# A change to a kernel

A Trainium2 kernel in raw Bass. Each change is traced through the code before it is run; then its result is given, and at the end why.

## The inputs

From the reference program:

~~~python
D_MODEL = 1024
BATCH = 1
SEQ = 512
DEPTH = 2
DEC_BATCH = 1
DEC_SEQ = 256
PAST_LEN = 128
N_MIXERS = 2
N_A = (DEPTH + 1) // 2
N_B = DEPTH // 2
CHUNK = 64
EPS = 1e-6
MLSTM_HEADS = 4
MLSTM_QK = D_MODEL // 2
MLSTM_V = D_MODEL
MLSTM_DK = MLSTM_QK // MLSTM_HEADS
MLSTM_DV = MLSTM_V // MLSTM_HEADS
MLSTM_IN = 2 * MLSTM_QK + 2 * MLSTM_V + 4 * MLSTM_HEADS
M_INIT = -1e30
GLA_HEADS = 4
GLA_K = D_MODEL // 2
GLA_V = D_MODEL
GLA_DK = GLA_K // GLA_HEADS
GLA_DV = GLA_V // GLA_HEADS
GLA_RANK = 16
GLA_TAU = 16.0
GLA_IN = 2 * GLA_K + 2 * GLA_V + 2 * GLA_RANK
D_FF = ((8 * D_MODEL // 3 + 255) // 256) * 256
kernel_name = "bidir_mlstm_gla_hybrid_encoder"
_drawn_inputs = setup_inputs
def setup_inputs(seed: int = 0) -> dict:
    key = jax.random.key(seed)
    ks = jax.random.split(key, 20)
    f32 = jnp.float32
    nrm = lambda k, s, sc: jax.random.normal(k, s, f32) * sc
    gate_offset = jnp.repeat(jnp.array([0.0, 3.0, 0.0, 3.0], f32), MLSTM_HEADS)
    return {
        "x_prompt": nrm(ks[0], (BATCH, SEQ, D_MODEL), 1.0),
        "x_sample": nrm(ks[1], (DEC_BATCH, DEC_SEQ, D_MODEL), 1.0),
        "norm_mix_g": 1.0 + nrm(ks[2], (DEPTH, D_MODEL), 0.02),
        "norm_ffn_g": 1.0 + nrm(ks[3], (DEPTH, D_MODEL), 0.02),
        "norm_final_g": 1.0 + nrm(ks[4], (D_MODEL,), 0.02),
        "mlstm_w_in": nrm(ks[5], (N_A, D_MODEL, MLSTM_IN), D_MODEL ** -0.5),
        "mlstm_b_gate": gate_offset + nrm(ks[6], (N_A, 4 * MLSTM_HEADS), 0.1),
        "mlstm_head_g": 1.0 + nrm(ks[7], (N_A, MLSTM_V), 0.02),
        "mlstm_w_out": nrm(ks[8], (N_A, MLSTM_V, D_MODEL), MLSTM_V ** -0.5),
        "gla_w_in": nrm(ks[9], (N_B, D_MODEL, GLA_IN), D_MODEL ** -0.5),
        "gla_w_a2": nrm(ks[10], (N_B, 2, GLA_RANK, GLA_K), GLA_RANK ** -0.5),
        "gla_b_a": nrm(ks[11], (N_B, 2, GLA_K), 0.1),
        "gla_head_g": 1.0 + nrm(ks[12], (N_B, GLA_V), 0.02),
        "gla_w_out": nrm(ks[13], (N_B, GLA_V, D_MODEL), GLA_V ** -0.5),
        "ffn_w_gu": nrm(ks[14], (DEPTH, D_MODEL, 2 * D_FF), D_MODEL ** -0.5),
        "ffn_w_down": nrm(ks[15], (DEPTH, D_FF, D_MODEL), D_FF ** -0.5),
    }
def setup_inputs(seed=0):
    import zlib
    import numpy as np
    out = dict(_drawn_inputs(seed))
    spreads = {}
    factors = {'norm_ffn_g': 2.774,
     'norm_final_g': 2.872,
     'mlstm_head_g': 3.997,
     'gla_b_a': 2.954,
     'gla_head_g': 6.312}
    for name, (base, spread) in spreads.items():
        noise = np.random.default_rng([zlib.crc32(name.encode()), seed]).standard_normal(out[name].shape)
        drawn = base * np.exp(spread * noise) if base else spread * noise
        out[name] = __import__('jax').numpy.asarray(drawn.astype(out[name].dtype))
    for name, factor in factors.items():
        out[name] = (out[name] * factor).astype(out[name].dtype)
    return out
~~~

## The kernel

This version passes the check below. Parts that the changes do not touch are left out, as marked.

~~~python
from contextlib import ExitStack
import concourse.bass as bass
from concourse import mybir
F32 = mybir.dt.float32
F32R = mybir.dt.float32r
ALU = mybir.AluOpType
ACT = mybir.ActivationFunctionType
P = 128
SEQS = (512, 256)
T = sum(SEQS)
HT = T // 2
TT = T // P
D = 1024
KC = D // P
# ... lines 15 to 19 left out
W = 256
EPS = 1e-6
M_INIT = -1e30
# ... lines 23 to 29 stand in the diff
PDN = tuple(p + nb // 2 for p, nb in zip(PGU, BLOCKS))
# ... lines 31 to 36 stand in the diff
X_ACT = (4, 5)
X_TAKEN = {i: n + 1 for n, i in enumerate(i for i in range(2 * KC) if i not in X_ACT)}
NORM_S = (0, 32, 48, 80)
Y_S = (16, 64)
FIRST_T = (0, 0, 0, 0, 4, 4)
LAST_T = (3, 3, 3, 3, 5, 5)
# ... lines 43 to 45 left out
GATE_BANK = 4
# ... lines 47 to 60 left out
def offsets():
    out, at = {}, [0, 0]
# ... lines 63 to 69 left out
def build(nc, x_prompt, x_sample, norm_mix_g, norm_ffn_g, norm_final_g,
# ... lines 71 to 77 left out
    with ExitStack() as ctx:
# ... lines 79 to 99 left out
        raw, w_hi, w_lo = zip(slot_0, slot_1)
# ... lines 101 to 104 left out
        ht = sb("ht", [P, 4, HT])
# ... lines 106 to 113 left out
        sq_sum = sb("sq_sum", [P, 2, HT])
# ... lines 115 to 139 left out
        h_hi = sb("h_hi", [P, KC, T], F32R)
        h_lo = sb("h_lo", [P, KC, T], F32R)
# ... lines 142 to 149 left out
        HR = -(-HV // 4) * 4
        with ExitStack() as r:
            xs = sb("xs", [P, TT, D], F32, r)
        with ExitStack() as r:
            y_parts = sb("y_parts", [P, NH, HR], F32R, r)
        qkv = sb("qkv", [P, NH, HR])
        with ExitStack() as r:
# ... lines 157 to 164 left out
            with ExitStack() as r2:
                sg = sb("sg", [P, 4, HT], F32, r2)
                at = sb("at", [P, 4, HT], F32, r2)
                w_a2_raw = sb("w_a2_raw", [96, 2, QK], F32, r2)
        o_gate = sb("o_gate", [P, KC, T])
        bank = [ctx.enter_context(nc.psum_tensor(f"bank{i}", [P, 512], F32)) for i in range(8)]
        halves = [slice(0, HT), slice(HT, T)]
# ... lines 172 to 189 left out
        def h_chunk(c, half):
            return qkv[:, c // 2, (2 + c % 2) * T:(3 + c % 2) * T][:, halves[half]]
        def t_parts(n):
            def row(r):
                return y_parts[:, r, 0:2 * T].rearrange("p (a t) -> p a t", a=4)
# ... lines 195 to 201 stand in the diff
        x_loaded = [sem(f"x_loaded{t}") for t in range(TT)]
        vec_loaded, bias_loaded, a2_loaded = sem("vec_loaded"), sem("bias_loaded"), sem("a2_loaded")
        gate_w_loaded = sem("gate_w_loaded")
# ... lines 205 to 210 left out
        w_hi_ready, w_lo_ready = sem("w_hi_ready"), sem("w_lo_ready")
        mm_done = [sem(f"mm_done{s}") for s in range(2)]
        taken = [sem(f"taken{s}") for s in range(2)]
# ... lines 214 to 216 left out
        sq_mul, sq_acc = sem("sq_mul"), sem("sq_acc")
        ss_done, ln_done, rstd_done = sem("ss_done"), sem("ln_done"), sem("rstd_done")
        ht_ready, hi_ready, lo_ready = sem("ht_ready"), sem("hi_ready"), sem("lo_ready")
# ... lines 220 to 224 left out
        a_hi_done, a_ready = sem("a_hi_done"), sem("a_ready")
# ... lines 226 to 242 left out
        op_sum, op_hi, op_lo, p_done = sem("op_sum"), sem("op_hi"), sem("op_lo"), sem("p_done")
        p_copied, c_read, s_act, at_done = sem("p_copied"), sem("c_read"), sem("s_act"), sem("at_done")
        group_sq, t_sum, t_hi, t_lo = sem("group_sq"), sem("t_sum"), sem("t_hi"), sem("t_lo")
# ... lines 246 to 248 left out
        def _(sp):
            def load_x(t):
                src = x_prompt[0, t * P:(t + 1) * P, :] if t < 4 else x_sample[0, (t - 4) * P:(t - 3) * P, :]
# ... lines 252 to 341 left out
        def _(pe):
            def mm(out, lhsT, rhs, start, stop):
                return nc.tensor.matmul(out, lhsT, rhs, start=start, stop=stop)
            def side_by_side(groups, parts, half, kdim, before=None, k_from=0, k_end=True):
# ... lines 346 to 355 left out
                        last = mm(out, wl(k), r0, False, end)
                        if end:
                            lasts.append(last)
# ... lines 359 to 365 stand in the diff
            def of_tile(s, g):
                cs = slice(g % 2 * P, (g % 2 + 1) * P)
                return bank[4 * s + g][:, 0:HT], lambda k: w_hi[s][:, k, cs], lambda k: w_lo[s][:, k, cs]
            def tile_group(s, g, parts, kdim, before=None):
                last, = side_by_side([of_tile(s, g)], parts, g // 2, kdim, before)
                last.then_inc(mm_done[s], 1)
            def tile_seq(q, s, parts, kdim, before=(None,) * 4, hook=None):
                hook = hook or {}
                tile_begin(q, s)
                for g in range(4):
                    tile_group(s, g, parts, kdim, before[g])
                    if g in hook:
                        hook[g]()
            def sum_squares(e, half):
                pe.wait_ge(sq_acc, 16 * e - 2 + 2 * half)
# ... lines 381 to 385 left out
            def fast_tile(q, s, sp, L=None):
# ... lines 387 to 398 left out
                pe.wait_ge(taken[s], 4 * q)
                pe.wait_ge(op_lo, 6 * u + 1)
                product(0, 0, *h_parts(0, 0)).then_inc(p_done, 1)
                if L is not None:
                    pe.wait_ge(t_lo, 4 * L + 1)
                pe.wait_ge(op_lo, 6 * u + 2)
                product(1, 1, *t_parts(2)).then_inc(p_done, 1)
                if L is not None:
                    pe.wait_ge(t_lo, 4 * L + 2)
                pe.wait_ge(op_lo, 6 * u + 3)
                product(2, 2, *t_parts(3)).then_inc(p_done, 1)
# ... lines 410 to 421 stand in the diff
                pe.wait_ge(c_read, 6 * u + 2)
                product(6, 2, *h_parts(1, 1)).then_inc(mm_done[s], 4)
# ... lines 424 to 721 left out
            for L in range(2):
# ... lines 723 to 811 left out
                def first_sum(q, e):
                    pe.wait_ge(taken[0], 4 * (q + 1))
                    sum_squares(e, 0)
                tile_seq(q + 1, 0, y_of, KC)
                tile_seq(q + 1, 1, y_of, KC, hook={2: lambda: first_sum(q + 1, e + 1)})
                for b, nb in enumerate(BLOCKS):
                    n_pairs = nb // 2
                    start = 0
                    if b == 0:
                        q = q0 + PGU[0]
                        for half in range(2):
                            for s in range(2):
                                if half == 0:
                                    tile_begin(q, s)
                                gs = (2 * half, 2 * half + 1)
                                if s == 0:
                                    for last in side_by_side([of_tile(0, g) for g in gs], h_of, half, KC,
# ... lines 829 to 863 stand in the diff
                    pe.wait_ge(last_sq, 1)
                for t in range(3 * half, 3 * half + 3):
                    ts = slice((t - 3 * half) * P, (t - 3 * half + 1) * P)
                    out = bank[0 if half == 0 else 5][:, t:t + 1]
                    last = mm(out, sq_sum[:, half, ts], ones[:, 0:1], True, half == 0)
# ... lines 869 to 871 left out
            pe.wait_ge(taken[0], 8 * PAIRS)
            token_sums(0)
            for n in range(2 * TT):
                t, hf = divmod(n, 2)
                pe.wait_ge(fin_scaled, 12 + t // 3 * 2 + 2 if hf else 12)
                if n == 3:
                    pe.wait_ge(taken[1], 8 * PAIRS)
# ... lines 879 to 886 left out
        def _(act):
            def split(q, s, wait=True, nb=KC):
                act.wait_ge(raw_loaded[s], 16 * (q + 1))
                if wait:
                    act.wait_ge(mm_done[s], 4 * q)
                nc.scalar.copy(w_hi[s][:, 0:nb, :], raw[s][:, 0:nb, :]).then_inc(w_hi_ready, 1)
# ... lines 893 to 897 left out
            def take_gate(L, u):
                h, g = divmod(u, 4)
                src = take(PAIRS * L + PO + h // 2, h % 2, g, GATE_BANK)
# ... lines 901 to 906 left out
            def high(s, out, src=None):
                act.wait_ge(ht_ready, s + 1)
                nc.scalar.copy(out, ht[:, s % 4, :] if src is None else src).then_inc(hi_ready, 1)
            def fast_high(q, s, u, j, after_plain=False):
                if j == 0:
                    act.wait_ge(raw_loaded[s], 16 * (q + 1))
                if after_plain:
                    act.wait_ge(mm_done[j // 4], 4 * q)
                elif j < 6:
                    act.wait_ge(p_done, 6 * (u - 1) + j + 1)
                else:
                    act.wait_ge(mm_done[1 - s], 4 * q + 4 * s)
                if j == 1:
                    act.wait_ge(op_sum, 4 * u + 3)
# ... lines 921 to 927 stand in the diff
                    plain = nb is not None and s == 1
                    if u:
                        act.wait_ge(c_read, 6 * u - 3)
                    act.wait_ge(p_done, 6 * u + 1)
                    nc.scalar.copy(u_tmp[:, 0, :], bank[4 * s][:, 0:HT]).then_inc(p_copied, 1)
                    if not plain:
                        fast_high(nq, ns, u + 1, 0)
                        fast_high(nq, ns, u + 1, 1)
                        fast_high(nq, ns, u + 1, 2)
# ... lines 937 to 961 stand in the diff
                act.wait_ge(t_sum, 4 * L + (4 if n == 4 else 3))
# ... lines 963 to 983 stand in the diff
                act.wait_ge(ss_done, 2 * e + half + 1)
                nc.scalar.activation(rstd[:, half, :], bank[3 * half if e else 7][:, 0:HT], ACT.Ln,
# ... lines 986 to 988 left out
            def norm_high(e, half, chunks=range(KC)):
                for c in chunks:
                    high(NORM_S[e] + 8 * half + c, h_hi[:, c, halves[half]],
                         h_chunk(c, half) if e % 2 else None)
            def squares(q, e, ns):
                for n in ns:
                    i, s, g = n // 8, n // 4 % 2, n % 4
                    c = 4 * i + 2 * s + g % 2
                    act.wait_ge(taken[s], 4 * (q + i) + g + 1)
                    src = xT[:, c, halves[g // 2]]
                    if c == 0:
# ... lines 1000 to 1014 stand in the diff
            def y_high(L, h, g):
                high(Y_S[L] + 4 * h + g, y_hi[2 * h + g % 2][:, halves[g // 2]])
            def take(q, s, g, b=None):
                act.wait_ge(mm_done[s], 4 * q + (g + 1))
                return bank[4 * s + g if b is None else b][:, 0:HT]
# ... lines 1020 to 1240 left out
            for L in range(2):
                q0 = PAIRS * L
                for kind in range(2):
                    q = q0 + kind
                    for s in range(2):
                        for g in range(4):
                            h = 2 * s + g % 2
                            src = take(q, s, g)
# ... lines 1249 to 1290 left out
                split(q0 + POUT + 1, 1)
                split(q0 + PGU[0], 0)
                norm(2 * L + 1, q0 + PGU[0])
                for b, nb in enumerate(BLOCKS):
                    n_pairs = nb // 2
# ... lines 1296 to 1302 stand in the diff
                        src = gate_raw[:, :, :].rearrange("p k (b r) -> p k b r", b=1)
                        dst = g_hi[:, :, :].rearrange("p k (b r) -> p k b r", b=4)[:, :, 0:3, :]
                        nc.scalar.copy(dst, src.to_broadcast([P, KC, 3, 2 * RANK])).then_inc(gw_hi, 1)
                    if L == 0 and b == 1:
                        act.wait_ge(a2_loaded, 16 * 6)
                        act.wait_ge(gw_lo, 3)
                        nc.scalar.copy(w_a2[:, :, :], w_a2_raw[:, :, :]).then_inc(a2_split, 1)
# ... lines 1310 to 1316 stand in the diff
                        log_exp_table()
                        squares(q, 2 * L + 2, range(0, 4))
                        split(q + 1, 0, nb=nb)
                        squares(q, 2 * L + 2, range(4, 8))
# ... lines 1321 to 1345 left out
        def _(dve):
            V = nc.vector
            def split(q, s, nb=KC):
                dve.wait_ge(w_hi_ready, 2 * q + s + 1)
                V.tensor_tensor(w_lo[s][:, 0:nb, :], raw[s][:, 0:nb, :], w_hi[s][:, 0:nb, :].bitcast(F32),
                                ALU.subtract).then_inc(w_lo_ready, 1)
# ... lines 1352 to 1358 left out
            def fast_sums(q, s, u, e=None):
                if e is not None:
                    dve.wait_ge(ss_done, 2 * e + 2)
                dve.wait_ge(raw_loaded[s], 16 * (q + 1))
                if u:
                    dve.wait_ge(op_lo, 6 * u - 3)
                    dve.wait_ge(op_sum, 4 * u)
                V.tensor_tensor(s_tmp[:, 0, :, :], w_block(s, 0, 0), w_block(s, 1, 0), ALU.subtract).then_inc(op_sum, 1)
                dve.wait_ge(op_sum, 4 * u + 1)
                V.tensor_tensor(w_block(s, 1, 0), w_block(s, 1, 0), w_block(s, 1, 1), ALU.add).then_inc(op_sum, 1)
                dve.wait_ge(op_sum, 4 * u + 2)
                V.tensor_tensor(s_tmp[:, 1, :, :], w_block(s, 1, 0), w_block(s, 0, 0), ALU.subtract).then_inc(op_sum, 1)
            def fast_low(q, s, u, j):
                if j < 6:
                    dve.wait_ge(op_hi, 6 * u + j + 1)
                else:
                    dve.wait_ge(w_hi_ready, 2 * q + s + 1)
                V.tensor_tensor(unit(w_lo, j), w_source(s, j), unit(w_hi, j).bitcast(F32), ALU.subtract
                                ).then_inc(op_lo if j < 6 else w_lo_ready, 1)
                if j == 0:
                    dve.wait_ge(op_sum, 4 * u + 3)
# ... lines 1380 to 1386 stand in the diff
                    plain = nb is not None and s == 1
                    dst = at if s else sg
                    p1, v, u1, u2 = u_tmp[:, 0, :], u_tmp[:, 1, :], rstd[:, 0, :], rstd[:, 1, :]
                    out = [bank[4 * s + b][:, 0:HT] for b in range(4)]
                    def times(n, g):
                        dve.wait_ge(s_act, 4 * sp + n)
                        V.tensor_tensor(at[:, g, :], at[:, g, :], sg[:, g, :], ALU.mult).then_inc(at_done, 1)
# ... lines 1394 to 1396 left out
                    dve.wait_ge(p_done, 6 * u + 2)
                    dve.wait_ge(p_copied, u + 1)
                    if u:
                        dve.wait_ge(taken[1 - s], 4 * q + 4 * s)
                    V.tensor_tensor(u1, p1, out[1], ALU.add).then_inc(c_read, 1)
                    if not plain:
                        fast_low(nq, ns, u + 1, 1)
                    dve.wait_ge(p_done, 6 * u + 3)
                    dve.wait_ge(c_read, 6 * u + 1)
                    V.tensor_tensor(u2, u1, out[2], ALU.add).then_inc(c_read, 1)
                    if not plain:
                        fast_low(nq, ns, u + 1, 2)
                    dve.wait_ge(p_done, 6 * u + 4)
                    if s == 0:
                        dve.wait_ge(taken[1], 4 * q)
                        if sp:
                            dve.wait_ge(at_done, 4 * sp)
                    else:
                        dve.wait_ge(a_ready, 4 * f + 4)
                    V.tensor_tensor(dst[:, 0, :], p1, out[3], ALU.add).then_inc(c_read, 1)
                    if not plain:
                        fast_low(nq, ns, u + 1, 3)
# ... lines 1419 to 1424 stand in the diff
                    V.tensor_tensor(dst[:, 3, :], u2, out[0], ALU.add).then_inc(c_read, 1)
                    if not plain:
                        fast_low(nq, ns, u + 1, 4)
# ... lines 1428 to 1435 stand in the diff
                        fast_low(nq, ns, u + 1, 5)
# ... lines 1437 to 1442 stand in the diff
                    if not plain:
                        fast_low(nq, ns, u + 1, 6)
                    if s == 1:
# ... lines 1446 to 1451 stand in the diff
                hi, lo = [p.rearrange("p (h c) t -> p h c t", h=2) for p in t_parts(n)]
                V.tensor_tensor(lo, t_source(n), hi.bitcast(F32), ALU.subtract).then_inc(t_lo, 1)
            def first_pair(L, q, f, e):
                def times(g):
                    dve.wait_ge(mm_done[1], 4 * q + (g + 1))
# ... lines 1457 to 1486 stand in the diff
                    s = NORM_S[e] + 8 * half + c
                    if e % 2:
                        V.scalar_tensor_tensor(out=h_chunk(c, half), in0=xT[:, c, halves[half]],
                                               scalar=gain[e][:, c:c + 1], in1=rstd[:, half, :], op0=ALU.mult,
                                               op1=ALU.mult).then_inc(ht_ready, 1)
                        continue
                    ring(s)
                    V.scalar_tensor_tensor(out=ht[:, s % 4, :], in0=xT[:, c, halves[half]], scalar=gain[e][:, c:c + 1],
                                           in1=rstd[:, half, :], op0=ALU.mult, op1=ALU.mult).then_inc(ht_ready, 1)
            def add_residual(q, s, g, c):
                dve.wait_ge(mm_done[s], 4 * q + (g + 1))
                dve.wait_ge(taken[s], 4 * q + g)
                hs = halves[g // 2]
                if isinstance(c, int):
                    x, src = xT[:, c, hs], bank[4 * s + g][:, 0:HT]
                else:
                    x = xT[:, bass.ds(c, 1), hs]
                    src = bank[4 * s + g][:, 0:HT].rearrange("p (a n) -> p a n", a=1)
                V.tensor_tensor(x, x, src, ALU.add).then_inc(taken[s], 1)
# ... lines 1506 to 1514 left out
            def mlstm():
                row = (lambda d, h: 32 * d + h)
                def weights(h, k, piece):
# ... lines 1518 to 1522 left out
                    first = FIRST_T[j] * P
                    src = bank[j][:, t0 - first:t0 - first + w] if j < 4 else \
# ... lines 1525 to 1783 left out
            for L in range(2):
# ... lines 1785 to 1851 left out
                def last_pair(q, c, e, back=False):
                    if back:
# ... lines 1854 to 1870 stand in the diff
                                        ALU.mult).then_inc(fin_scaled, 1)
                    for g in range(4):
                        add_residual(q, 0, g, 4 + g % 2)
                    dve.wait_ge(taken[0], 4 * q + 4)
                    for half in range(2):
                        for c in range(6):
                            scaled(c, half)
                    for g in range(4):
# ... lines 1879 to 1885 stand in the diff
                        add_residual(q, 0, g, c + g % 2)
# ... lines 1887 to 1895 stand in the diff
                        add_residual(q, 1, g, c + (2 + g % 2))
# ... lines 1897 to 1904 stand in the diff
                    n_pairs = nb // 2
                    f0 = FFP * L + sum(BLOCKS[:b]) // 2
# ... lines 1907 to 1913 stand in the diff
                        hi = g_hi[:, :, :].rearrange("p k (b r) -> p k b r", b=4)[:, :, 0:3, :]
                        lo = g_lo[:, :, :].rearrange("p k (b r) -> p k b r", b=4)[:, :, 0:3, :]
                        V.tensor_tensor(lo, src.to_broadcast([P, KC, 3, 2 * RANK]), hi.bitcast(F32), ALU.subtract
                                        ).then_inc(gw_lo, 1)
                    if L == 0 and b == 1:
# ... lines 1919 to 1927 stand in the diff
                        else:
                            final_pair(q0 + PDN[b] + 1)
# ... lines 1930 to 1942 left out
        def _(pool):
            G = nc.gpsimd
            sq_steps = [1]
            def square(src, first, half, n):
# ... lines 1947 to 1949 left out
                pool.wait_ge(sq_acc, n)
                G.tensor_tensor(sq_new[:, :], src, src, ALU.mult).then_inc(sq_mul, 1)
                sq_steps[0] += 1
                pool.wait_ge(sq_mul, sq_steps[0])
                G.tensor_tensor(sq_sum[:, half, :], sq_sum[:, half, :], sq_new[:, :], ALU.add).then_inc(sq_acc, 1)
            def low(s, out, hi, src=None):
                pool.wait_ge(hi_ready, s + 1)
                G.tensor_tensor(out, ht[:, s % 4, :] if src is None else src, hi.bitcast(F32), ALU.subtract).then_inc(lo_ready, 1)
            def norm_low(e, half, chunks=range(KC)):
                for c in chunks:
                    low(NORM_S[e] + 8 * half + c, h_lo[:, c, halves[half]], h_hi[:, c, halves[half]],
                        h_chunk(c, half) if e % 2 else None)
            def y_low(L, h, g):
# ... lines 1963 to 1985 stand in the diff
                G.affine_select(out=ap, in_=ap, pattern=pat, compare_op=ALU.is_ge, fill=0.0, base=0,
                                channel_multiplier=-sign).then_inc(done, 1)
# ... lines 1988 to 2037 left out
            G.memset(gate_bias[:, :], 0.0).then_inc(consts, 1)
            G.memset(den[:, :], 0.0).then_inc(a_ready, 4)
            G.memset(g_cols[:, :], 0.0)
            G.memset(g_hi[:, :, :].bitcast(mybir.dt.uint32), 0)
            G.memset(g_lo[:, :, :].bitcast(mybir.dt.uint32), 0).then_inc(gw_zero, 1)
            pool.wait_ge(lo_ready, 1)
            norm_low(0, 0, range(1, KC))
            norm_low(0, 1)
            for L in range(2):
                q0 = PAIRS * L
                (gla if L else mlstm)()
                squares(q0 + POUT, 2 * L + 1)
# ... lines 2050 to 2068 stand in the diff
                        G.memset(w_a2_raw[:, :, :], 0.0).then_inc(a2_zero, 1)
                squares(q0 + PDN[-1], 2 * L + 2)
_INS = ["x_prompt", "x_sample", "norm_mix_g", "norm_ffn_g", "norm_final_g", "mlstm_w_in", "mlstm_b_gate",
# ... lines 2072 to 2089 left out
~~~

## The check

Each version is built for the chip and then run in the instruction-level simulator with its race detector on. The run must end, and the outputs must be finite and agree with the reference within bounds. A version can fail by a data race, a semaphore race, a deadlock, NaN or inf, wrong values, a read of memory that it has not written, or a refusal by the build. The simulator fills memory that was never written with NaN and refuses most reads of bytes that still belong to an earlier tile. The race detector takes semaphore waits and drains, with what follows from them, as order. Queue order serves between TensorE's matmuls and transposes, except in the row-tile case below; on another engine it does not order a compute instruction's write after an earlier compute instruction's read, whatever the distance. It also counts as data races, when nothing orders them, two engines on one PSUM bank and 32-partition quadrant, reads included; two matmuls from different row tiles of one tiling mode into one bank and quadrant; and two Pool instructions in which different Q7 cores both read or both write the same 16 partitions, the cores being counted from each operand's start partition. A wait on an engine's compute instruction covers its earlier compute instructions. Most reads of SBUF or PSUM bytes last written under another tensor's name are refused, padding included.

## Change 1, to the kernel above

~~~diff
--- before.py
+++ after.py
@@ -23,7 +23,7 @@
 GLA_TAU = 16.0
 RANK = 16
 PIVOT = P // 2 - 1
-BLOCKS = (4, 2, 4, 4, 4, 4)
+BLOCKS = (2, 4, 4, 4, 4, 4)
 PAIRS = 8 + sum(BLOCKS) // 2 + 2 * len(BLOCKS)
 PQ, PK, PVAL, PO, POUT = 0, 1, 2, 4, 6
 PGU = tuple(8 + sum(BLOCKS[:b]) // 2 + 2 * b for b in range(len(BLOCKS)))
@@ -31,6 +31,7 @@
 FFP = sum(BLOCKS) // 2
 FAST = tuple(sum(BLOCKS[:b]) // 2 - 1 for b in range(len(BLOCKS)))
 ORDER = (0, 3, 1, 2)
+GROUP_SQ = (0, 0, 1, 15, 16)
 SEEN = tuple(ORDER.index(g) + 1 for g in range(4))
 X_BANK = (2, 3, 5, 6, 0, 1, 3, 2, 5, 6, 3, 2, 5, 6, 3, 2)
 X_REUSE = {6: 1, 7: 0, 8: 2, 9: 3, 10: 6, 11: 7, 12: 8, 13: 9, 14: 10, 15: 11}
@@ -195,7 +196,9 @@
             return ((row(0), row(1)), (row(2), row(3)),
                     (t3_hi[:, :, :], t3_lo[:, :, :]),
                     (h_hi[:, 0:4, halves[1]], h_lo[:, 0:4, halves[1]]))[n - 1]
-        def a_part(part, k):
+        def a_part(part, k, b):
+            if b == 0:
+                return y_parts[:, part, k * T:(k + 1) * T]
             return y_parts[:, 2 * (k // 2) + part, (2 + k % 2) * T:(3 + k % 2) * T]
         def t_source(n):
             return (h_block(0, 0), h_block(1, 1), h_block(0, 1), h_block(1, 0))[n - 1]
@@ -359,7 +362,8 @@
                 return lasts
             h_of = (lambda k: h_hi[:, k, :]), (lambda k: h_lo[:, k, :])
             y_of = (lambda k: y_hi[k]), (lambda k: y_lo[k])
-            a_of = (lambda k: a_part(0, k)), (lambda k: a_part(1, k))
+            def a_of(b):
+                return (lambda k: a_part(0, k, b)), (lambda k: a_part(1, k, b))
             def tile_begin(q, s):
                 pe.wait_ge(w_lo_ready, 2 * q + s + 1)
                 pe.wait_ge(taken[s], 4 * q)
@@ -410,12 +414,10 @@
                 pe.wait_ge(op_lo, 6 * u + 4)
                 product(3, 3, *h_parts(1, 0)).then_inc(p_done, 1)
                 if L is not None:
-                    pe.wait_ge(t_lo, 4 * L + 3)
+                    pe.wait_ge(t_lo, 4 * L + 4)
                 pe.wait_ge(op_lo, 6 * u + 5)
                 pe.wait_ge(c_read, 6 * u + 1)
                 product(4, 0, *t_parts(1)).then_inc(p_done, 1)
-                if L is not None:
-                    pe.wait_ge(t_lo, 4 * L + 4)
                 pe.wait_ge(op_lo, 6 * u + 6)
                 product(5, 1, *t_parts(4)).then_inc(p_done, 1)
                 pe.wait_ge(w_lo_ready, 2 * q + s + 1)
@@ -829,35 +831,38 @@
                                                              parts_of(e + 1, half)):
                                         last.then_inc(mm_done[0], 1)
                                 else:
-                                    tile_group(1, gs[0], h_of, KC)
                                     if half == 0:
                                         sum_squares(e + 1, 1)
+                                    tile_group(1, gs[0], h_of, KC)
                                     tile_group(1, gs[1], h_of, KC)
+                        start = 1
+                    if b == 1:
                         for s in range(2):
-                            fast_tile(q + 1, s, 10 * L, L)
-                        start = 2
+                            fast_tile(q0 + PGU[1], s, 10 * L, L)
+                        start = 1
                     for i in range(start, n_pairs):
                         for s in range(2):
                             fast_tile(i + q0 + PGU[b], s, i + (10 * L + FAST[b]))
                     f0 = 4 * (FFP * L + sum(BLOCKS[:b]) // 2) + 4
                     def a_before(half):
                         def before(k):
-                            pe.wait_ge(a_ready, f0 + 4 * (k // 2) + SEEN[2 * half + k % 2])
+                            g = 2 * half + k % 2
+                            pe.wait_ge(a_ready, f0 + 4 * (k // 2) + (SEEN[g] if b else g + 1))
                         return before
                     q = q0 + PDN[b]
                     if b + 1 < len(BLOCKS):
                         with pe.Fori(0, 2) as i:
                             pe.wait_ge(a_ready, f0 + 4 * n_pairs - 3)
-                            tile_seq(i + q, 0, a_of, nb, (a_before(0), None, a_before(1), None))
-                            tile_seq(i + q, 1, a_of, nb)
+                            tile_seq(i + q, 0, a_of(b), nb, (a_before(0), None, a_before(1), None))
+                            tile_seq(i + q, 1, a_of(b), nb)
                     else:
-                        tile_seq(q, 0, a_of, nb, (a_before(0), None, a_before(1), None))
-                        tile_seq(q, 1, a_of, nb)
-                        tile_seq(q + 1, 0, a_of, nb)
+                        tile_seq(q, 0, a_of(b), nb, (a_before(0), None, a_before(1), None))
+                        tile_seq(q, 1, a_of(b), nb)
+                        tile_seq(q + 1, 0, a_of(b), nb)
                         if L == 0:
-                            tile_seq(q + 1, 1, a_of, nb, hook={2: lambda: first_sum(q + 1, e + 2)})
+                            tile_seq(q + 1, 1, a_of(b), nb, hook={2: lambda: first_sum(q + 1, e + 2)})
                         else:
-                            tile_seq(q + 1, 1, a_of, nb)
+                            tile_seq(q + 1, 1, a_of(b), nb)
             def token_sums(half):
                 pe.wait_ge(sq_acc, 62 + half)
                 if half == 1:
@@ -921,7 +926,10 @@
                 if j == 6:
                     act.wait_ge(op_sum, 4 * u + 4)
                 nc.scalar.copy(unit(w_hi, j), w_source(s, j)).then_inc(op_hi if j < 6 else w_hi_ready, 1)
-            def fast_pair(q, sp, nb):
+            def a_high(g, done, at_least, b, i):
+                act.wait_ge(done, at_least)
+                nc.scalar.copy(a_part(0, 2 * i + g % 2, b)[:, halves[g // 2]], at[:, g, :]).then_inc(a_hi_done, 1)
+            def fast_pair(q, sp, nb, b, i):
                 for s in range(2):
                     u = 2 * sp + s
                     nq, ns = (q, 1) if s == 0 else (q + 1, 0)
@@ -937,25 +945,35 @@
                     if s == 0:
                         act.wait_ge(c_read, 6 * u + 3)
                         nc.scalar.activation(sg[:, 0, :], sg[:, 0, :], ACT.Silu).then_inc(s_act, 1)
+                    if plain:
+                        act.wait_ge(p_done, 6 * u + 2)
+                        split(q + 1, 0, nb=nb)
+                    else:
+                        fast_high(nq, ns, u + 1, 3)
+                    if s == 1:
+                        a_high(0, at_done, 4 * sp + 1, b, i)
                     if not plain:
-                        fast_high(nq, ns, u + 1, 3)
                         fast_high(nq, ns, u + 1, 4)
                     if s == 0:
                         act.wait_ge(c_read, 6 * u + 5)
                         nc.scalar.activation(sg[:, 3, :], sg[:, 3, :], ACT.Silu).then_inc(s_act, 1)
+                    else:
+                        a_high(3, at_done, 4 * sp + 2, b, i)
                     if not plain:
                         fast_high(nq, ns, u + 1, 5)
                     if s == 0:
                         act.wait_ge(c_read, 6 * u + 6)
                         nc.scalar.activation(sg[:, 1, :], sg[:, 1, :], ACT.Silu).then_inc(s_act, 1)
+                    else:
+                        a_high(1, at_done, 4 * sp + 3, b, i)
                     if not plain:
                         fast_high(nq, ns, u + 1, 6)
                     if s == 0:
                         act.wait_ge(taken[0], 4 * q + 4)
                         nc.scalar.activation(sg[:, 2, :], sg[:, 2, :], ACT.Silu).then_inc(s_act, 1)
+                    else:
+                        a_high(2, at_done, 4 * sp + 4, b, i)
                     if plain:
-                        act.wait_ge(p_done, 6 * u + 2)
-                        split(q + 1, 0, nb=nb)
                         act.wait_ge(p_done, 6 * u + 6)
                         split(q + 1, 1, nb=nb)
             def t_high(L, n):
@@ -963,21 +981,30 @@
                 dst = t_parts(n)[0].rearrange("p (h c) t -> p h c t", h=2)
                 nc.scalar.copy(dst, t_source(n)).then_inc(t_hi, 1)
             def first_pair(L, q):
-                u = 20 * L
-                for g in range(4):
+                def gate(g):
                     act.wait_ge(taken[1], 4 * q + (g - 3))
                     src = take(q, 0, g)
                     nc.scalar.activation(sg[:, g, :], src, ACT.Silu).then_inc(taken[0], 1)
-                    if g == 1:
-                        for n in (2, 3, 1):
-                            t_high(L, n)
+                gate(0)
+                gate(1)
+                for g in range(2):
+                    a_high(g, taken[1], 4 * q + g + 1, 0, 0)
+                gate(2)
+                gate(3)
+                split(q + 1, 0, nb=BLOCKS[0])
+                t_high(L, 2)
+                t_high(L, 3)
+                for g in range(2, 4):
+                    a_high(g, taken[1], 4 * q + g + 1, 0, 0)
+                split(q + 1, 1, nb=BLOCKS[0])
+                t_high(L, 4)
+            def first_operands(L, q):
+                u = 20 * L
                 for j in range(5):
-                    fast_high(q + 1, 0, u, j, True)
-                act.wait_ge(mm_done[0], 4 * q + 4)
-                act.wait_ge(mm_done[1], 4 * q + 4)
-                t_high(L, 4)
-                fast_high(q + 1, 0, u, 5, True)
-                fast_high(q + 1, 0, u, 6, True)
+                    fast_high(q, 0, u, j, True)
+                t_high(L, 1)
+                fast_high(q, 0, u, 5, True)
+                fast_high(q, 0, u, 6, True)
             def log_exp_table():
                 nc.scalar.preload_act_table_set("natural_log_exp_and_others")
             def norm_rstd(e, half):
@@ -1000,15 +1027,15 @@
                         act.wait_ge(ss_done, 2 * (e - 1) + g // 2 + 1)
                         nc.scalar.activation(sq_sum[:, g // 2, :], src, ACT.Square).then_inc(sq_acc, 1)
                         continue
-                    if n >= 5:
+                    if n >= 5 and e % 2 == 0:
                         act.wait_ge(sq_acc, 16 * (e - 1) + max(n - 3, 3))
                     nc.scalar.activation(sg[:, n % 4, :], src, ACT.Square).then_inc(group_sq, 1)
             def norm(e, q):
                 log_exp_table()
                 norm_rstd(e, 0)
-                norm_high(e, 0)
-                if e == 2:
-                    squares(q - 2, 2, (15,))
+                norm_high(e, 0, range(4))
+                squares(q - 2, e, (15,))
+                norm_high(e, 0, range(4, KC))
                 split(q, 1)
                 norm_rstd(e, 1)
                 norm_high(e, 1)
@@ -1296,7 +1323,8 @@
                     if b == 0:
                         first_pair(L, q0 + PGU[0])
                     for i in range(1 if b == 0 else 0, n_pairs):
-                        fast_pair(i + q0 + PGU[b], i + 10 * L + FAST[b], nb if i == n_pairs - 1 else None)
+                        fast_pair(i + q0 + PGU[b], i + 10 * L + FAST[b], nb if i == n_pairs - 1 else None,
+                                  b, i)
                     if L == 0 and b == 0:
                         act.wait_ge(gate_w_loaded, 32)
                         act.wait_ge(gw_zero, 2)
@@ -1310,7 +1338,9 @@
                     if b + 1 < len(BLOCKS):
                         for s in range(2):
                             split(q0 + PDN[b] + 1, s, nb=nb)
-                        for j in range(7):
+                        if b == 0:
+                            first_operands(L, q0 + PGU[1])
+                        for j in range(7 if b else 0):
                             fast_high(q0 + PGU[b + 1], 0, 2 * (10 * L + FAST[b + 1]), j, True)
                     else:
                         q = q0 + PDN[b]
@@ -1380,7 +1410,12 @@
                     dve.wait_ge(op_lo, 6 * u + 1)
                     V.tensor_tensor(w_block(s, 0, 0), w_block(s, 0, 1), s_tmp[:, 1, :, :], ALU.subtract
                                     ).then_inc(op_sum, 1)
-            def fast_pair(q, sp, f, nb):
+            def a_low(f, n, g, b, i):
+                dve.wait_ge(a_hi_done, 4 * f + n)
+                dve.wait_ge(a_ready, 4 * f + n + 3)
+                hi, lo = [a_part(part, 2 * i + g % 2, b)[:, halves[g // 2]] for part in range(2)]
+                V.tensor_tensor(lo, at[:, g, :], hi.bitcast(F32), ALU.subtract).then_inc(a_ready, 1)
+            def fast_pair(q, sp, f, nb, b, i):
                 for s in range(2):
                     u = 2 * sp + s
                     nq, ns = (q, 1) if s == 0 else (q + 1, 0)
@@ -1419,6 +1454,8 @@
                     if s == 1:
                         dve.wait_ge(c_read, 6 * u + 3)
                         times(1, 0)
+                    if plain:
+                        split(q + 1, 0, nb)
                     dve.wait_ge(p_done, 6 * u + 5)
                     dve.wait_ge(c_read, 6 * u + 2)
                     V.tensor_tensor(v, u1, out[0], ALU.add).then_inc(c_read, 1)
@@ -1428,8 +1465,6 @@
                     if s == 1:
                         dve.wait_ge(c_read, 6 * u + 5)
                         times(2, 3)
-                    if plain:
-                        split(q + 1, 0, nb)
                     dve.wait_ge(p_done, 6 * u + 6)
                     V.tensor_tensor(dst[:, 1, :], u2, out[1], ALU.subtract).then_inc(c_read, 1)
                     if not plain:
@@ -1437,6 +1472,8 @@
                     if s == 1:
                         dve.wait_ge(c_read, 6 * u + 6)
                         times(3, 1)
+                    if plain:
+                        a_low(f, 3, 1, b, i)
                     dve.wait_ge(mm_done[s], 4 * q + 4)
                     dve.wait_ge(c_read, 6 * u + 4)
                     V.tensor_tensor(dst[:, 2, :], v, out[2], ALU.add).then_inc(taken[s], 4)
@@ -1446,6 +1483,7 @@
                         dve.wait_ge(taken[1], 4 * q + 4)
                         times(4, 2)
                     if plain:
+                        a_low(f, 4, 2, b, i)
                         split(q + 1, 1, nb)
             def t_low(L, n, i):
                 dve.wait_ge(t_hi, 4 * L + i)
@@ -1457,30 +1495,38 @@
                     dve.wait_ge(taken[0], 4 * q + (g + 1))
                     dve.wait_ge(a_ready, 4 * f + 4)
                     V.tensor_tensor(at[:, g, :], sg[:, g, :], bank[4 + g][:, 0:HT], ALU.mult).then_inc(taken[1], 1)
-                u = 20 * L
                 times(0)
+                times(1)
                 dve.wait_ge(lo_ready, NORM_S[e] + 16)
                 b11, b12, b21, b22 = h_block(0, 0), h_block(0, 1), h_block(1, 0), h_block(1, 1)
                 V.tensor_tensor(b11, b12, b11, ALU.subtract).then_inc(t_sum, 1)
                 dve.wait_ge(t_sum, 4 * L + 1)
                 V.tensor_tensor(b12, b22, b12, ALU.subtract).then_inc(t_sum, 1)
-                times(1)
                 dve.wait_ge(t_sum, 4 * L + 2)
                 V.tensor_tensor(b22, b22, b11, ALU.subtract).then_inc(t_sum, 1)
                 dve.wait_ge(t_sum, 4 * L + 3)
                 V.tensor_tensor(b21, b22, b21, ALU.subtract).then_inc(t_sum, 1)
+                split(q + 1, 0, BLOCKS[0])
                 t_low(L, 2, 1)
+                times(2)
                 t_low(L, 3, 2)
-                t_low(L, 1, 3)
-                fast_sums(q + 1, 0, u, e)
-                times(2)
-                for j in range(4):
-                    fast_low(q + 1, 0, u, j)
                 times(3)
-                fast_low(q + 1, 0, u, 4)
-                t_low(L, 4, 4)
-                fast_low(q + 1, 0, u, 5)
-                fast_low(q + 1, 0, u, 6)
+                a_low(f, 3, 2, 0, 0)
+                a_low(f, 4, 3, 0, 0)
+                split(q + 1, 1, BLOCKS[0])
+            def norm_second(e):
+                def low(c):
+                    s = NORM_S[e] + KC + c
+                    dve.wait_ge(hi_ready, s + 1)
+                    dve.wait_ge(lo_ready, s)
+                    src = h_chunk(c, 1) if e % 2 else ht[:, s % 4, :]
+                    V.tensor_tensor(h_lo[:, c, halves[1]], src, h_hi[:, c, halves[1]].bitcast(F32), ALU.subtract
+                                    ).then_inc(lo_ready, 1)
+                for c in range(KC):
+                    norm_half(e, 1, (c,))
+                    if c:
+                        low(c - 1)
+                low(KC - 1)
             def norm_half(e, half, chunks=range(KC)):
                 dve.wait_ge(rstd_done, 2 * e + half + 1)
                 for c in chunks:
@@ -1854,17 +1900,26 @@
                         dve.wait_ge(x_back[2], 16 * (L + 1))
                     for g in range(4):
                         add_residual(q, 0, g, c + g % 2)
-                    split(q + 1, 0)
                     if back:
                         dve.wait_ge(x_back[3], 16 * (L + 1))
-                    for g in range(3):
-                        add_residual(q, 1, g, c + 2 + g % 2)
-                    norm_half(e, 0)
+                    add_residual(q, 1, 0, c + 2)
+                    dve.wait_ge(w_hi_ready, 2 * (q + 1) + 1)
+                    V.tensor_tensor(w_lo[0][:, 0:4, :], raw[0][:, 0:4, :], w_hi[0][:, 0:4, :].bitcast(F32),
+                                    ALU.subtract)
+                    add_residual(q, 1, 1, c + 3)
+                    V.tensor_tensor(w_lo[0][:, 4:8, :], raw[0][:, 4:8, :], w_hi[0][:, 4:8, :].bitcast(F32),
+                                    ALU.subtract).then_inc(w_lo_ready, 1)
+                    add_residual(q, 1, 2, c + 2)
+                    norm_half(e, 0, range(4))
                     add_residual(q, 1, 3, c + 3)
+                    norm_half(e, 0, range(4, KC))
+                    dve.wait_ge(group_sq, GROUP_SQ[e + 1])
+                    dve.wait_ge(sq_acc, 16 * e - 1)
+                    V.tensor_tensor(sq_sum[:, 1, :], sq_sum[:, 1, :], sg[:, 3, :], ALU.add).then_inc(sq_acc, 1)
                     split(q + 1, 1)
                     if e == 2:
                         gates_taken(1, 0)
-                    norm_half(e, 1)
+                    norm_second(e)
                 def final_pair(q):
                     def scaled(c, half):
                         V.tensor_scalar(y_fin[:, c, halves[half]], xT[:, c, halves[half]], gain[4][:, c:c + 1], None,
@@ -1879,7 +1934,7 @@
                         add_residual(q, 1, g, 6 + g % 2)
                         dve.wait_ge(taken[1], 4 * q + g + 1)
                         scaled(6 + g % 2, g // 2)
-                def pair(q, c, back=False, fast=None, nb=KC):
+                def pair(q, c, back=False, fast=None, nb=KC, first=None):
                     if back:
                         dve.wait_ge(x_back[0], 16 * (L + 1))
                     for g in range(4):
@@ -1887,9 +1942,9 @@
                     if fast is None:
                         split(q + 1, 0, nb)
                     else:
-                        fast_sums(q + 1, 0, fast)
-                        for j in range(4):
-                            fast_low(q + 1, 0, fast, j)
+                        fast_sums(q + 1, 0, fast, None if first is None else 2 * L + 1)
+                        fast_low(q + 1, 0, fast, 0)
+                        fast_low(q + 1, 0, fast, 1)
                     if back:
                         dve.wait_ge(x_back[1], 16 * (L + 1))
                     for g in range(4):
@@ -1897,8 +1952,12 @@
                     if fast is None:
                         split(q + 1, 1, nb)
                     else:
-                        for j in range(4, 7):
+                        for j in range(2, 7):
                             fast_low(q + 1, 0, fast, j)
+                            if first == 1 and j == 4:
+                                t_low(L, 1, 4)
+                    if first == 4:
+                        t_low(L, 4, 3)
                 pair(q0 + POUT, 0, True)
                 last_pair(q0 + POUT + 1, 4, 2 * L + 1, True)
                 for b, nb in enumerate(BLOCKS):
@@ -1907,7 +1966,7 @@
                     if b == 0:
                         first_pair(L, q0 + PGU[0], f0, 2 * L + 1)
                     for i in range(1 if b == 0 else 0, n_pairs):
-                        fast_pair(i + q0 + PGU[b], i + 10 * L + FAST[b], i + f0, nb if i == n_pairs - 1 else None)
+                        fast_pair(i + q0 + PGU[b], i + 10 * L + FAST[b], i + f0, nb if i == n_pairs - 1 else None, b, i)
                     if L == 0 and b == 0:
                         dve.wait_ge(gw_hi, 3)
                         src = gate_raw[:, :, :].rearrange("p k (b r) -> p k b r", b=1)
@@ -1919,9 +1978,9 @@
                         dve.wait_ge(a2_split, 1)
                         w = w_a2[32:64, :, :]
                         V.tensor_tensor(w, w_a2_raw[32:64, :, :], w.bitcast(F32), ALU.subtract).then_inc(a2_split, 1)
-                    pair(q0 + PDN[b], 0, nb=nb)
+                    pair(q0 + PDN[b], 0, nb=nb, first=None if b else 4)
                     if b + 1 < len(BLOCKS):
-                        pair(q0 + PDN[b] + 1, 4, fast=2 * (10 * L + FAST[b + 1]))
+                        pair(q0 + PDN[b] + 1, 4, fast=2 * (10 * L + FAST[b + 1]), first=None if b else 1)
                     else:
                         if L == 0:
                             last_pair(q0 + PDN[b] + 1, 4, 2)
@@ -1963,23 +2022,21 @@
                 c, hs = 2 * h + g % 2, halves[g // 2]
                 low(Y_S[L] + 4 * h + g, y_lo[c][:, hs], y_hi[c][:, hs])
             def squares(q, e):
-                for n in range(16 if e < 4 else 15):
+                for n in range(15):
                     i, s, g = n // 8, n // 4 % 2, n % 4
                     c = 4 * i + 2 * s + g % 2
-                    if n == 15:
-                        norm_low(e, 0)
                     if c == 0 and e % 2:
                         pool.wait_ge(ss_done, 2 * (e - 1) + g // 2 + 1)
                     pool.wait_ge(taken[s], 4 * (q + i) + g + 1)
                     if e % 2:
                         square(xT[:, c, halves[g // 2]], c == 0, g // 2, 16 * (e - 1) + n)
                     elif c:
-                        pool.wait_ge(group_sq, 14 * (e // 2 - 1) + max(1, n - 1))
+                        pool.wait_ge(group_sq, GROUP_SQ[e] + max(1, n - 1))
                         pool.wait_ge(sq_acc, 16 * (e - 1) + n)
                         G.tensor_tensor(sq_sum[:, g // 2, :], sq_sum[:, g // 2, :], sg[:, n % 4, :], ALU.add
                                         ).then_inc(sq_acc, 1)
                 if e < 4:
-                    norm_low(e, 1)
+                    norm_low(e, 0)
             def causal(ap, d, tiles, done):
                 sign = 1 if d == 0 else -1
                 pat = [[sign, P]] if tiles == 1 else [[0, tiles], [sign, P]]
@@ -2050,19 +2107,13 @@
                 for b, nb in enumerate(BLOCKS):
                     f0 = FFP * L + sum(BLOCKS[:b]) // 2
                     def activated(f, n, i, g):
-                        hi, lo = [a_part(part, 2 * i + g % 2)[:, halves[g // 2]] for part in range(2)]
-                        G.tensor_copy(hi, at[:, g, :]).then_inc(a_hi_done, 1)
+                        hi, lo = [a_part(part, 2 * i + g % 2, b)[:, halves[g // 2]] for part in range(2)]
                         pool.wait_ge(a_hi_done, 4 * f + n)
                         G.tensor_tensor(lo, at[:, g, :], hi.bitcast(F32), ALU.subtract).then_inc(a_ready, 1)
-                    if b == 0:
-                        pool.wait_ge(t_lo, 4 * L + 3)
-                        for g in range(4):
-                            pool.wait_ge(taken[1], 4 * (q0 + PGU[0]) + (g + 1))
-                            activated(f0, g + 1, 0, g)
-                    for i in range(1 if b == 0 else 0, nb // 2):
-                        for n, g in enumerate(ORDER):
-                            pool.wait_ge(at_done, 4 * (i + 10 * L + FAST[b]) + (n + 1))
-                            activated(i + f0, n + 1, i, g)
+                    for i in range(nb // 2):
+                        for n, g in enumerate(ORDER if b else range(4)):
+                            if n < 2 or i < nb // 2 - 1:
+                                activated(i + f0, n + 1, i, g)
                     if L == 0 and b == 0:
                         G.memset(g_hi[:, :, :].bitcast(mybir.dt.uint32), 0)
                         G.memset(g_lo[:, :, :].bitcast(mybir.dt.uint32), 0).then_inc(gw_zero, 1)
~~~

### Trace

1. Inventory of the diff.
 - BLOCKS becomes (2,4,4,4,4,4); new GROUP_SQ.
 - `a_part` takes b; block 0 uses y_parts rows 0,1, columns 0:2T.
 - PE: `a_of(b)`, t_lo waits regrouped, `sum_squares(e+1, 1)` one tile earlier, fast tiles with L in block 1, `a_before` by b.
 - ACT: `a_high` (a_hi_done) replaces Pool's copy; `first_pair` splits its down weights; `first_operands` is new; square 15 of every norm goes into sg.
 - DVE: `a_low`, `norm_second`, the last sq_sum add, the two-piece split, moved t_low.
 - Pool: loses square 15, half-1 lows, the copies and the last lows of each block.

2. Constants. The sum stays 22, so PAIRS and FFP=11 stay. PGU[0]=8, PDN[0]=9, PGU[1]=11. FAST[0]=-1, FAST[1]=0, FAST[2]=2. Fast pairs: block 1 i=0 gives sp=10L, i=1 gives 10L+1, block 2 begins at 10L+2. PE passes 10*L with `start = 1`, ACT and DVE pass `i + 10 * L + FAST[b]`; all agree. Block 0 has n_pairs=1, so its fast loop is empty.

3. Does block 0's a collide with t? t_parts(1) is rows 0,1, columns 0:2T, exactly the block-0 a. The write of t 1 is now in `first_operands`, after fast_high j=0..4, which wait `mm_done[j // 4]` at 4*q with q=q0+11. For L=0 that is 44 on both slots, so down pairs 9 and 10 are finished. DVE's t_low(L,1,4) waits t_hi 4L+4. Rows 2,3 hold t 2 and are disjoint. The earlier y contents are read by PE before the gate tile whose mm_done[0] ACT takes. No overlap survives.

4. Does t's order agree? ACT issues t_high 2,3,4,1; DVE uses t_low indices 1,2,3,4 for them. PE waits 4L+1 before t 2, 4L+2 before t 3, 4L+4 before t 1 and t 4. t 4 overwrites h_hi[:,0:4,halves[1]], still operand of the plain gate tile; `t_high(L, 4)` follows splits of q+1 on both slots, each waiting mm_done at 4(q+1). The old two explicit waits are thereby replaced. Its source b21 needs t_sum 4L+4, which t_high has for n=4.

5. First pair, run for q=8. ACT: gate 0, gate 1, a_high 0 and 1 (taken[1] 33, 34), gates 2 and 3, split(9,0), t_high 2, 3, a_high 2, 3, split(9,1), t_high 4. DVE: times 0, 1, four sums, split(9,0), t_low 2, times 2, t_low 3, times 3, a_low 3, 4, split(9,1). Could ACT's a_high 2 block something DVE needs before times 2? DVE needs split(9,0) and t_high 2, both ahead of a_high 2. The sums wait lo_ready NORM_S+16, which DVE's own norm_second supplies. No cycle.

6. a_ready begins at 4. Pool gives 4f+5 and 4f+6 for the last pair; a_low n=3 waits 4f+6 and gives 4f+7, n=4 waits 4f+7. Earlier pairs keep Pool for all four. Pool's next pair waits a_hi_done, reached only after later DVE products, so the two incrementers are ordered. PE in block 0 waits f0+g+1 in g order; later blocks use SEEN. DVE rewrites at only after a_ready 4f+4 and then waits for all lows before it.

7. Plain end of a fast pair. ACT: split(q+1,0) after p_done 6u+2, a_high 0, 3, 1, 2, then split(q+1,1). DVE: times 1, split 0, times 2, times 3, a_low 3, taken, times 4, a_low 4, split 1. a_low 3 needs a_high(1), needing at_done 4sp+3, already issued; it also needs Pool's first two lows. Non-plain: fast_high 3 precedes a_high 0 as DVE's fast_low 3 precedes times 1; the same holds for 4, 5 and 6. Neither queue waits on the other's later entry.

8. group_sq. e=1 adds 1, e=2 adds 14 (n=0 and n=2 have c==0), e=3 adds 1. Totals 1, 15, 16, equal to GROUP_SQ[2..4]. Pool at e=2, n=1 waits 2; n=3 waits 3; n=14 waits 14, its own thirteenth square. DVE waits 1, 15, 16 for e=1,2,3 and sq_acc 16e-1, so PE's half-1 sum at 16e is met. At e=4 token_sums' 62 and 63 come from Pool's n=13 and 14.

9. Is sg free for square 15 at odd e? ACT waits taken[1] for the last residual of the output projection, which depends on the mixer's finished y; the whole of sg[:,3,:] is written before DVE reads it. At e=2 the wait is sq_acc 28, so n=11's read of the same slot is over. `norm` now lacks its e==2 guard: would a call with e=0 miscount? The starting code of ACT is left out; Pool's separate c=0 treatment and GROUP_SQ[1]=0 fit a start that does not go through `norm`, though no printed line settles it.

10. Norm halves. DVE issues chunks 0..3 of half 0 without needing ACT's highs of that norm; ACT's square 15 then needs residual g=3, which DVE issues next; Pool begins lows after n=14. `norm_second` waits hi_ready s+1 and lo_ready s, from NORM_S+8, so increments stay sequential. At c=4 the even-e ring needs the low of c=0, issued after c=1. The half-1 sum comes from sq_acc added before split(q+1,1), which PE's tile_begin for slot 1 needs first. Bank 3 is overwritten by gate g=3 only after half 1's first low, hence after the rstd read.

11. The split in two pieces signals w_lo_ready once, on the second; a wait on that instruction covers the first. The partial sums and copies are SBUF operands of matching fp32 and F32R kinds. Pool touches no PSUM, as the Trainium skill's PSUM page requires. The gate memset on Pool still follows block 0's lows, and ACT waits gw_zero 2.

12. SP's loading loop is left out; nothing printed contradicts the new block order. The riskiest access is ACT's t_high 1 over block 0's a, closed by `mm_done[j // 4]` at 4*q in fast_high. The counts and queue orders close, so the forecast is a pass, with the remaining doubt in the unguarded `norm` and unseen lines.

Verdict before the run: it passes the check (chance of passing: 79 in 100).

### Result

The version passed the check. It also gave the right result on a Trainium2 chip.

## Why change 1 passed

A near version deadlocked:

~~~text
DeadlockException: Deadlock detected!
simulate(): machine quiescent with 48 timeline(s) still parked — deadlock:
  core 0 I-11843: parked on SemWait { wait: SyncWait { sync_type: semaphore, id: 208, ant_name: Some("at_done"), wait_mode: sem_ge_imm, wait_value: Some(1), wait_reg: None }, receive_overhead_ns: 8 }
  core 0 I-14921: parked on SemWait { wait: SyncWait { sync_type: semaphore, id: 202, ant_name: Some("op_hi"), wait_mode: sem_ge_imm, wait_value: Some(16), wait_reg: None }, receive_overhead_ns: 7 }
[cut]
~~~

From that version to this one:

~~~diff
--- before.py
+++ after.py
@@ -946,6 +946,4 @@
                         act.wait_ge(c_read, 6 * u + 3)
                         nc.scalar.activation(sg[:, 0, :], sg[:, 0, :], ACT.Silu).then_inc(s_act, 1)
-                    else:
-                        a_high(0, at_done, 4 * sp + 1, b, i)
                     if plain:
                         act.wait_ge(p_done, 6 * u + 2)
@@ -953,4 +951,7 @@
                     else:
                         fast_high(nq, ns, u + 1, 3)
+                    if s == 1:
+                        a_high(0, at_done, 4 * sp + 1, b, i)
+                    if not plain:
                         fast_high(nq, ns, u + 1, 4)
                     if s == 0:
~~~

The riskiest place is ACT's new `a_high(0, ...)` in the second half of a fast pair. DVE issues `fast_low(nq, ns, u + 1, 3)` before `times(1, 0)`, the product that raises at_done. ACT must therefore issue `fast_high(nq, ns, u + 1, 3)` before it waits for that product. The printed `else:` branch holding that fast_high stands ahead of `a_high(0, at_done, 4 * sp + 1, b, i)`, so it does.

The near version had the two reversed. The numbers fit block 1's first pair, L=0, i=0, sp=0, s=1, u=1, which is not plain since nb is None. ACT is parked at at_done 4*0+1 = 1. DVE is parked at op_hi 6*2+3+1 = 16, inside fast_low for unit 2, j=3. That 16th increment comes from the fast_high queued behind ACT's wait, and at_done's first from the times queued behind DVE's wait: a cycle. The message prints the semaphores and values; that I-11843 is ACT and I-14921 DVE is likely, not printed.

The rule comes from the code: two in-order queues must not each wait on an entry the other has placed later. The plain branch was not caught in it: DVE issues `times(1, 0)` before `split(q + 1, 0, nb)`.

The trace in hindsight. The forecast was right. Step 7 decided it: "fast_high 3 precedes a_high 0 as DVE's fast_low 3 precedes times 1", recounted for 4, 5 and 6 and correct; the near version breaks exactly this order. Step 11 is loose to the point of false: the memset "still follows block 0's lows" holds for Pool's own two (n < 2); the other two are DVE's a_low, and no printed wait puts the memset after them. They touch other tensors, so nothing follows from it. Step 9's doubt about `norm` with e=0 and step 12's about SP's loading rested on left-out lines; the pass settles both for this version.

To carry over. When a step is moved onto another engine's in-order queue and waits for a product there, compare the order of each producer and consumer on both queues, separately for the plain and non-plain branch.
